# A change to a kernel

A Trainium2 kernel in Tile for eight cores. Each change is traced through the code before it is run; then its result is given, and at the end why.

## The reference

~~~python
import jax, jax.numpy as jnp
from jax import lax
import numpy as np
D_MODEL = 2048
BATCH = 1
SEQ = 256
DEPTH = 1
N_MEM = 256
EPS = 1e-5
D_MIX = D_MODEL
D_A = D_MIX // 2
D_B = D_MIX - D_A
CHUNK = 128
A_GROUPS = 8
A_GROUP_DIM = D_A // A_GROUPS
HEAD_DIM = 64
B_Q_HEADS = D_B // HEAD_DIM
B_KV_HEADS = 2
B_GROUP = B_Q_HEADS // B_KV_HEADS
WINDOW = 128
BLOCK = 128
X_HEADS = 4
X_HEAD_DIM = D_MODEL // X_HEADS
D_FF = 5632
IN_COLS = 2 * D_A + D_B + 2 * B_KV_HEADS * HEAD_DIM
NEG = -1e30
kernel_name = "hybrid_sgu_swa_sink_macaron_layer"
def rmsnorm(x, g):
    xf = x.astype(jnp.float32)
    y = xf * lax.rsqrt(jnp.mean(xf * xf, axis=-1, keepdims=True) + EPS)
    return (y * g.astype(jnp.float32)).astype(x.dtype)
def swiglu(x, w_gate, w_up, w_down):
    return (jax.nn.silu(x @ w_gate) * (x @ w_up)) @ w_down
def spatial_gating(z_uv, g_v, w_s, b_s):
    b, s, _ = z_uv.shape
    z = jax.nn.gelu(z_uv, approximate=False)
    u, v = z[..., :D_A], z[..., D_A:]
    v = rmsnorm(v, g_v)
    v = v.reshape(b, s // CHUNK, CHUNK, A_GROUPS, A_GROUP_DIM)
    causal = jnp.tril(jnp.ones((CHUNK, CHUNK), dtype=bool))
    ws = jnp.where(causal[None], w_s, jnp.zeros_like(w_s))
    sv = jnp.einsum('gts,bnsgc->bntgc', ws, v) + jnp.transpose(b_s)[None, None, :, :, None]
    return u * sv.reshape(b, s, D_A)
def window_attention_sinks(q, k, v, sinks):
    b, s, _ = q.shape
    nb = s // BLOCK
    q = q.reshape(b, nb, BLOCK, B_KV_HEADS, B_GROUP, HEAD_DIM)
    k = k.reshape(b, nb, BLOCK, B_KV_HEADS, HEAD_DIM)
    v = v.reshape(b, nb, BLOCK, B_KV_HEADS, HEAD_DIM)
    pad = ((0, 0), (1, 0), (0, 0), (0, 0), (0, 0))
    kk = jnp.concatenate([jnp.pad(k, pad)[:, :-1], k], axis=2)
    vv = jnp.concatenate([jnp.pad(v, pad)[:, :-1], v], axis=2)
    scores = jnp.einsum('bnqkgd,bnskd->bnkgqs', q, kk,
                        preferred_element_type=jnp.float32) * (HEAD_DIM ** -0.5)
    qpos = jnp.arange(BLOCK)[:, None] + BLOCK
    kpos = jnp.arange(2 * BLOCK)[None, :]
    diff = qpos - kpos
    band = (diff >= 0) & (diff < WINDOW)
    first = (jnp.arange(nb)[:, None, None] == 0) & (kpos[None] < BLOCK)
    mask = band[None] & ~first
    scores = jnp.where(mask[None, :, None, None], scores, NEG)
    sink = jnp.broadcast_to(
        sinks.astype(jnp.float32).reshape(1, 1, B_KV_HEADS, B_GROUP, 1, 1),
        scores.shape[:-1] + (1,))
    probs = jax.nn.softmax(jnp.concatenate([scores, sink], axis=-1), axis=-1)[..., :-1]
    out = jnp.einsum('bnkgqs,bnskd->bnqkgd', probs.astype(vv.dtype), vv)
    return out.reshape(b, s, D_B)
def cross_attention(hn, memn, w_q, w_kv, w_o):
    b, s, _ = hn.shape
    m = memn.shape[1]
    q = (hn @ w_q).reshape(b, s, X_HEADS, X_HEAD_DIM)
    kv = memn @ w_kv
    k = kv[..., :D_MODEL].reshape(b, m, X_HEADS, X_HEAD_DIM)
    v = kv[..., D_MODEL:].reshape(b, m, X_HEADS, X_HEAD_DIM)
    scores = jnp.einsum('bshd,bmhd->bhsm', q, k,
                        preferred_element_type=jnp.float32) * (X_HEAD_DIM ** -0.5)
    probs = jax.nn.softmax(scores, axis=-1).astype(v.dtype)
    out = jnp.einsum('bhsm,bmhd->bshd', probs, v).reshape(b, s, D_MODEL)
    return out @ w_o
def setup_float32(seed: int = 0) -> dict:
    key = jax.random.key(0)
    ks = jax.random.split(key, 32)
    L, D, F = DEPTH, D_MODEL, D_FF
    def nrm(k, shape, scale):
        return jax.random.normal(k, shape, dtype=jnp.float32) * scale
    def gain(k, shape):
        return 1.0 + 0.05 * jax.random.normal(k, shape, dtype=jnp.float32)
    return {
        "x": nrm(ks[0], (BATCH, SEQ, D), 1.0),
        "mem": nrm(ks[1], (BATCH, N_MEM, D), 1.0),
        "g_ffn1": gain(ks[2], (L, D)),
        "w1_gate": nrm(ks[3], (L, D, F), D ** -0.5),
        "w1_up": nrm(ks[4], (L, D, F), D ** -0.5),
        "w1_down": nrm(ks[5], (L, F, D), F ** -0.5),
        "g_mix": gain(ks[6], (L, D)),
        "w_in": nrm(ks[7], (L, D, IN_COLS), D ** -0.5),
        "g_v": gain(ks[8], (L, D_A)),
        "w_s": nrm(ks[9], (L, A_GROUPS, CHUNK, CHUNK), 0.5 * CHUNK ** -0.5),
        "b_s": 1.0 + 0.1 * jax.random.normal(ks[10], (L, A_GROUPS, CHUNK), dtype=jnp.float32),
        "sinks": nrm(ks[11], (L, B_Q_HEADS), 0.5),
        "g_a_out": gain(ks[12], (L, D_A)),
        "g_b_out": gain(ks[13], (L, D_B)),
        "w_out": nrm(ks[14], (L, D_MIX, D), D_MIX ** -0.5),
        "g_x": gain(ks[15], (L, D)),
        "g_mem": gain(ks[16], (L, D)),
        "w_xq": nrm(ks[17], (L, D, D), D ** -0.5),
        "w_xkv": nrm(ks[18], (L, D, 2 * D), D ** -0.5),
        "w_xo": nrm(ks[19], (L, D, D), D ** -0.5),
        "g_ffn2": gain(ks[20], (L, D)),
        "w2_gate": nrm(ks[21], (L, D, F), D ** -0.5),
        "w2_up": nrm(ks[22], (L, D, F), D ** -0.5),
        "w2_down": nrm(ks[23], (L, F, D), F ** -0.5),
        "g_final": gain(ks[24], (D,)),
    }
def reference_float32(x, mem, g_ffn1, w1_gate, w1_up, w1_down, g_mix, w_in, g_v, w_s, b_s,
              sinks, g_a_out, g_b_out, w_out, g_x, g_mem, w_xq, w_xkv, w_xo,
              g_ffn2, w2_gate, w2_up, w2_down, g_final):
    o_q = 2 * D_A
    o_k = o_q + D_B
    o_v = o_k + B_KV_HEADS * HEAD_DIM
    h = x
    for l in range(DEPTH):
        h = h + 0.5 * swiglu(rmsnorm(h, g_ffn1[l]), w1_gate[l], w1_up[l], w1_down[l])
        z = rmsnorm(h, g_mix[l]) @ w_in[l]
        y_a = spatial_gating(z[..., :o_q], g_v[l], w_s[l], b_s[l])
        y_b = window_attention_sinks(z[..., o_q:o_k], z[..., o_k:o_v], z[..., o_v:], sinks[l])
        y = jnp.concatenate([rmsnorm(y_a, g_a_out[l]), rmsnorm(y_b, g_b_out[l])], axis=-1)
        h = h + y @ w_out[l]
        h = h + cross_attention(rmsnorm(h, g_x[l]), rmsnorm(mem, g_mem[l]),
                                w_xq[l], w_xkv[l], w_xo[l])
        h = h + 0.5 * swiglu(rmsnorm(h, g_ffn2[l]), w2_gate[l], w2_up[l], w2_down[l])
    return rmsnorm(h, g_final)
_drawn_inputs = setup_float32
def setup_float32(seed=0):
    import zlib
    import numpy as np
    out = dict(_drawn_inputs(seed))
    spreads = {}
    factors = {'g_v': 7.448, 'sinks': 4.316, 'g_x': 8.0, 'g_mem': 8.0, 'g_ffn2': 3.952}
    for name, (base, spread) in spreads.items():
        noise = np.random.default_rng([zlib.crc32(name.encode()), seed]).standard_normal(out[name].shape)
        drawn = base * np.exp(spread * noise) if base else spread * noise
        out[name] = __import__('jax').numpy.asarray(drawn.astype(out[name].dtype))
    for name, factor in factors.items():
        out[name] = (out[name] * factor).astype(out[name].dtype)
    return out
def setup_inputs():
    return {k: jnp.asarray(v).astype(jnp.bfloat16) for k, v in setup_float32(0).items()}
def reference(**inputs):
    out = reference_float32(**{k: v.astype(jnp.float32) for k, v in inputs.items()})
    return jax.tree.map(lambda v: v.astype(jnp.bfloat16), out)
~~~

## The kernel

This version passes the check below. Parts that the changes do not touch are left out, as marked.

~~~python
import ml_dtypes
import numpy as np
import concourse.tile as tile
import concourse.bass as bass
from concourse import mybir
from concourse.masks import make_identity
BF = mybir.dt.bfloat16
FP = mybir.dt.float16
F32 = mybir.dt.float32
C8 = ("core_a", "core_b", "hbm")
C4 = ("core_a", "core_b")
AF = mybir.ActivationFunctionType
ALU = mybir.AluOpType
AX = mybir.AxisListType
ET = mybir.EngineType
G = [list(range(8))]
EPS = 1e-5
NEG = -1e30
def input_shard_spec():
    return {
        "w1_gate": (None, None, C8), "w1_up": (None, None, C8), "w1_down": (None, C8, None),
        "w2_gate": (None, None, C8), "w2_up": (None, None, C8), "w2_down": (None, None, C8),
        "w_out": (None, None, C8), "w_xo": (None, None, C8), "w_xq": (None, None, C4),
        "g_mem": (None, C8), "g_mix": (None, C8), "g_x": (None, C8), "g_ffn2": (None, C8),
        "g_v": (None, C8), "g_a_out": (None, C8), "g_b_out": (None, C8), "g_final": (C8,),
        "w_s": (None, C8, None, None), "b_s": (None, C8, None), "sinks": (None, C8),
    }
def _tables():
    q = np.arange(128)[:, None]
    k = np.arange(128)[None, :]
    prev = np.where(k > q, 0.0, NEG)
    own = np.where(k <= q, 0.0, NEG)
    tri = (k >= q).astype(np.float64)
    return np.concatenate([prev, own, tri], axis=1).astype(ml_dtypes.bfloat16)
class K:
    def __init__(self, tc, ins, outs):
        self.tc, self.nc, self.ins, self.out = tc, tc.nc, ins, outs[0]
    def ps(self, shape, dt=F32, name="bank"):
        return self.pp.tile(shape, dt, tag="b", name=name)
    def wload(self, out, in_):
        d = self.nc.sync.dma_start(out=out, in_=in_)
        q = self.wq
        if len(q) >= self.depth:
            self.tc.add_manual_dep(
                d.ins, q[-self.depth].ins.name,
                mybir.DependencyInfo(mybir.DependencyClass.Sync, mybir.DependencyReason.DATA),
                reason="queue depth")
        q.append(d)
        if self.gate is not None:
            self.tc.add_manual_dep(
                d.ins, self.gate.ins.name,
                mybir.DependencyInfo(mybir.DependencyClass.Sync, mybir.DependencyReason.DATA),
                reason="paced load")
            self.gate = None
        return d
    def preload(self, func):
        self.nc.scalar.activation(self.junk[:], self.nhalf[:, 0:1], func)
    def rs_col(self, ss, n, inv, name):
        nc = self.nc
        t = self.sm.tile([128, n], F32, name=name + "_t")
        nc.vector.tensor_scalar(out=t[:], in0=ss, scalar1=inv, scalar2=EPS, op0=ALU.mult, op1=ALU.add)
        r = self.sm.tile([128, n], F32, name=name)
        nc.gpsimd.tensor_tensor(out=r[:], in0=t[:], in1=self.nhalf[:, 0:n], op=ALU.pow)
        return r
    def diag(self, col, n, name):
        V = self.nc.vector
        hi = self.sm.tile([128, n], BF, name=name + "_h")
        V.tensor_copy(hi[:], col[:, 0:n])
        lo = self.sm.tile([128, n], F32, name=name + "_l")
        V.tensor_tensor(out=lo[:], in0=col[:, 0:n], in1=hi[:], op=ALU.subtract)
        d = self.tmp.tile([128, 2, n, 128], BF, tag="diag", name=name)
        for i in range(n):
            for x, c in ((0, col), (1, lo)):
                V.tensor_scalar(out=d[:, x, i], in0=self.identB[:], scalar1=c[:, i:i + 1], scalar2=None, op0=ALU.mult)
        return d
    def ones_mm(self, p, d):
        for x in range(2):
            self.nc.tensor.matmul(p, self.ones[:], d[:, x].rearrange("p a b -> p (a b)"), start=x == 0, stop=x == 1)
    def bcast(self, d, n, out):
        p = self.ps([128, n * 128])
        self.ones_mm(p[:], d)
        self.nc.vector.tensor_copy(out, p[:])
    def send(self, out, in_, pat="R p f -> S p R f", rearrange=False):
        cc = self.cc
        s = cc.sems[self.nsem]
        self.nsem += 1
        kw = {"rearrange": pat} if rearrange else {"repeat": pat}
        inc = cc.remote_dma_broadcast_einops(out, in_, remote_sem=s, **kw)
        return (s, inc, out)
    def recv(self, tok):
        s, inc, out = tok
        self.cc.wait_inc(s, inc, acquire=[out])
    FT = (320, 448, 576, 0, 128, 256)
    def load_gu(self, w, gate, up):
        g = gate[0].rearrange("(k p) f -> p k f", p=128)
        u = up[0].rearrange("(k p) f -> p k f", p=128)
        for a, b in self.gu_groups:
            self.wload(w[:, a:b, 1024:1408], g[:, a:b, 320:704])
            self.wload(w[:, a:b, 576:1024], u[:, a:b, 256:704])
            self.wload(w[:, a:b, 256:576], g[:, a:b, 0:320])
            self.wload(w[:, a:b, 0:256], u[:, a:b, 0:256])
    def gu_cols(self, j, x):
        f = self.FT[j]
        if x == 0:
            return f + 256 if f < 320 else f + 704
        return f if f < 256 else f + 320
    def load_down(self, wd, wdt, w, order):
        v = w[0].rearrange("(r f) c -> f r c", r=8)
        for j in order:
            if j < 5:
                self.wload(wd[:, :, j, :], v[self.FT[j]:self.FT[j] + 128])
            else:
                vt = w[0].rearrange("(r two f) c -> two f r c", two=2, r=4)
                for i in range(2):
                    self.wload(wdt[i * 64:(i + 1) * 64], vt[i, 256:320])
    def act_piece(self, gate, up, rows, rsb, dst):
        nc, tmp = self.nc, self.tmp
        t = tmp.tile([128, 256], F32, tag="gt", name="gt")
        nc.vector.tensor_tensor(out=t[0:rows], in0=gate, in1=rsb[0:rows], op=ALU.mult)
        s = tmp.tile([128, 256], F32, tag="gs", name="gs")
        nc.scalar.activation(s[0:rows], t[0:rows], AF.Silu)
        u = tmp.tile([128, 256], F32, tag="gup", name="gup")
        upr = rsb[128 - rows:128]
        nc.vector.tensor_tensor(out=u[0:rows], in0=up, in1=upr, op=ALU.mult)
        nc.vector.tensor_tensor(out=dst, in0=s[0:rows], in1=u[0:rows], op=ALU.mult)
    def gate_up(self, w, rhs, korder, rsb_fn, groups, mid=None, done=None, late=None):
        nc = self.nc
        rsb = None
        for pos, (js, split) in enumerate(groups):
            banks = {j: self.ps([128, 2, 256], name="gu") for j in js}
            def mm(j, ki):
                k = korder[ki]
                st, sp = ki == 0, ki == 15
                if j == 5:
                    return nc.tensor.matmul(banks[5][:, 0], w[:, k, 512:640], rhs(k), start=st, stop=sp)
                for x in range(2):
                    f = self.gu_cols(j, x)
                    i = nc.tensor.matmul(banks[j][:, x], w[:, k, f:f + 128], rhs(k), start=st and x == 0, stop=sp, skip_group_check=True)
                return i
            for ki in range(split):
                for j in js:
                    i = mm(j, ki)
                    if ki == 0 and j == js[0]:
                        self.first = i
                if pos == 0 and ki == 3 and mid is not None:
                    mid()
            for j in js:
                for ki in range(split, 16):
                    mm(j, ki)
                if rsb is None:
                    rsb = rsb_fn()
                if j == 2 and late is not None:
                    late()
                n = 64 if j == 5 else 128
                a = self.acts.tile([n, 256], FP, tag="act%d" % j, name="act")
                if j == 5:
                    self.act_piece(banks[5][0:64, 0], banks[5][64:128, 0], 64, rsb, a[:])
                else:
                    self.act_piece(banks[j][:, 0], banks[j][:, 1], 128, rsb, a[:])
                done(j, a)
    def down_steps(self, wd, wdt, order):
        for j in order:
            for r in range(8):
                if j < 5:
                    yield j, self.actall[j][:, r], wd[:, r, j]
                elif r < 4:
                    yield 5, self.actall[5][:, 2 * r], wdt[:, r]
    def warm_up(self, n, x):
        p = self.ps([128, 128], name="wu")
        for _ in range(n):
            self.nc.tensor.matmul(p[:], x, x, start=True, stop=True)
    def fill(self, ns):
        while ns > 0 and self.fillers:
            try:
                ns -= next(self.fillers[0])
            except StopIteration:
                self.fillers.pop(0)
    def build(self):
        tc, nc, ins = self.tc, self.nc, self.ins
        self.wq, self.depth, self.nsem = [], 6, 0
        self.fillers, self.post, self.gate, self.warm = [], [], None, 24
        self.gu_groups = [(0, 2), (2, 4), (4, 6), (6, 8), (8, 12), (12, 16)]
        tab_d = nc.inline_tensor(_tables(), name="ktab")
        big, sm, tmp, rb = self.big, self.sm, self.tmp, self.rb
        mm, V, S, P = nc.tensor.matmul, nc.vector, nc.scalar, nc.gpsimd
        W1 = big.tile([128, 16, 1408], BF, tag="gu", name="W1")
        WD1 = big.tile([128, 5, 2048], BF, tag="wd", name="WD1")
        WD1t = big.tile([64, 2048], BF, tag="wdt", name="WD1t")
        xT = big.tile([128, 16, 256], FP, tag="t8a", name="xT")
        xn = big.tile([128, 2, 2048], BF, tag="t8b", name="xn")
        win_t = big.tile([128, 16, 576], BF, tag="win", name="win_t")
        self.actall = [rb.tile([128, 8, 256], FP, name="actall%d" % j) for j in range(6)]
        H0 = [rb.tile([128, 8, 256], FP, name="H0%d" % i) for i in range(2)]
        H1 = [rb.tile([128, 8, 256], FP, name="H1%d" % i) for i in range(2)]
        ssma = rb.tile([128, 8, 2], F32, name="ssma")
        ss1a = [rb.tile([128, 8, 1], F32, name="ss1a%d" % i) for i in range(2)]
        ssva = [rb.tile([128, 8, 1], F32, name="ssva%d" % i) for i in range(2)]
        ssya = [rb.tile([128, 8, 2], F32, name="ssya%d" % i) for i in range(2)]
        ss2a = rb.tile([128, 8, 1], F32, name="ss2a")
        ss3a = rb.tile([128, 8, 2], F32, name="ss3a")
        ssfa = [rb.tile([128, 8, 1 + i], F32, name="ssfa%d" % i) for i in range(2)]
        shared = self.actall + H0 + H1 + ss1a + ssva + ssya + ssfa + [ss2a, ss3a, ssma]
        F, Pall = H0, H0[1][:, :, 0:256]
        Kall, Vall, parts, Mall = self.actall[2:4], self.actall[0:2], self.actall[0:2], self.actall[4:6]
        gsA = sm.tile([16, 128], BF, name="gsA")
        gsB = sm.tile([11, 128], BF, name="gsB")
        x = ins["x"][0]
        nc.gpsimd.dma_start(out=gsA[:], in_=ins["g_ffn1"].rearrange("a (k p) -> (a k) p", p=128))
        for c in range(2):
            nc.sync.dma_start(out=xn[:, 0, c * 1024:(c + 1) * 1024], in_=x[0:128, c * 1024:(c + 1) * 1024])
            nc.scalar.dma_start(out=xn[:, 1, c * 1024:(c + 1) * 1024], in_=x[128:256, c * 1024:(c + 1) * 1024])
        identF = sm.tile([128, 128], F32, name="identF")
        make_identity(nc, identF[:])
        identF = identF[:]
        identB = self.identB = sm.tile([128, 128], BF, name="identB")
        V.tensor_copy(identB[:], identF)
        identH = sm.tile([128, 128], FP, name="identH")
        V.tensor_copy(identH[:], identF)
        ident2 = sm.tile([128, 128], BF, name="ident2")
        ident2H = sm.tile([128, 128], FP, name="ident2H")
        self.ones = sm.tile([128, 128], BF, name="ones")
        P.memset(self.ones[:], 1.0)
        onesB = sm.tile([128, 1], BF, name="onesB")
        P.memset(onesB[:], 1.0)
        self.nhalf = sm.tile([128, 4], F32, name="nhalf")
        P.memset(self.nhalf[:], -0.5)
        self.junk = sm.tile([128, 1], F32, name="junk")
        self.preload(AF.Silu)
        self.load_gu(W1, ins["w1_gate"], ins["w1_up"])
        pid = nc.sync.partition_id()
        mo = sm.tile([128, 2, 256], BF, name="mo")
        self.wload(mo[:], ins["mem"][0].rearrange("(h p) f -> p h f", p=128)[:, :, bass.ds(pid * 256, 256)])
        xo = sm.tile([128, 2, 256], BF, name="xo")
        kvl = sm.tile([128, 2, 256], BF, tag="part", name="kvl")
        self.wload(kvl[:], ins["w_in"][0].rearrange("(k p) f -> p k f", p=128)[:, bass.ds(pid * 2, 2), 3072:3328])
        for r, n, nm in ((0, 2, "g_mem"), (2, 2, "g_mix"), (4, 2, "g_x"), (6, 2, "g_ffn2"), (8, 1, "g_v"), (9, 1, "g_a_out"), (10, 1, "g_b_out")):
            nc.gpsimd.dma_start(out=gsB[r:r + n], in_=ins[nm].rearrange("a (k p) -> (a k) p", p=128))
        wsn = sm.tile([128, 128], BF, name="wsn")
        nc.sync.dma_start(out=wsn[:], in_=ins["w_s"][0, 0])
        bsb = sm.tile([128, 128], BF, name="bsb")
        nc.sync.dma_start(out=bsb[:], in_=ins["b_s"][0].to_broadcast([128, 128]))
        gfb = sm.tile([128, 256], BF, name="gfb")
        sinkb = sm.tile([128, 2], BF, name="sinkb")
        nc.sync.dma_start(out=sinkb[:], in_=ins["sinks"][:, :].to_broadcast([128, 2]))
        tab = sm.tile([128, 384], BF, tag="tab", name="tab")
        nc.sync.dma_start(out=tab[:], in_=tab_d[:, :])
        wdv = ins["w1_down"][0]
        for j in range(5):
            self.wload(WD1[:, j], wdv[self.FT[j]:self.FT[j] + 128])
        self.wload(WD1t[:], wdv[256:320])
        win = ins["w_in"][0].rearrange("(k p) f -> p k f", p=128)
        zero = sm.tile([128, 128], BF, tag="rsmb", name="zero")
        V.memset(zero[:], 0.0)
        wu = self.ps([128, 128], name="wu")
        for _ in range(self.warm):
            mm(wu[:], zero[:], zero[:], start=True, stop=True)
        gT = sm.tile([128, 27], F32, name="gT")
        gp = self.ps([128, 16], BF)
        nc.tensor.transpose(gp[:], gsA[:], identB[0:16, 0:16])
        V.tensor_copy(gT[:, 0:16], gp[:])
        gmem, gmix, gx, gf2 = gT[:, 16:18], gT[:, 18:20], gT[:, 20:22], gT[:, 22:24]
        gv, ga, gb = gT[:, 24:25], gT[:, 25:26], gT[:, 26:27]
        def transposes(k0, on_act):
            p = self.ps([128, 4, 256], BF, name="tp")
            for kk in range(4):
                for h in range(2):
                    nc.tensor.transpose(p[:, kk, h * 128:(h + 1) * 128], xn[:, h, (k0 + kk) * 128:(k0 + kk + 1) * 128], identB[:])
            if not on_act:
                V.tensor_tensor(out=xT[:, k0:k0 + 4], in0=p[:], in1=gT[:, k0:k0 + 4].unsqueeze(2).to_broadcast([128, 4, 256]), op=ALU.mult)
            else:
                for kk in range(4):
                    S.activation(xT[:, k0 + kk], p[:, kk], AF.Copy, scale=gT[:, k0 + kk:k0 + kk + 1])
        for k0 in range(0, 16, 4):
            transposes(k0, k0 == 4)
        rs1b = sm.tile([128, 256], F32, tag="rsb", name="rs1b")
        wsT = sm.tile([128, 128], FP, name="wsT")
        maskS = sm.tile([128, 2, 257], BF, name="maskS")
        ssx = sm.tile([128, 2], F32, name="ssx")
        st = {}
        def mid1():
            for h in range(2):
                j1 = sm.tile([128, 2048], BF, tag="hgx", name="j1")
                S.activation(j1[:], xn[:, h], AF.Square, accum_out=ssx[:, h:h + 1])
            pidv = st["pidv"] = nc.vector.partition_id()
            V.tensor_copy(xo[:], xn[:, :, bass.ds(pidv * 256, 256)])
            st["d"] = self.diag(self.rs_col(ssx[:], 2, 1.0 / 2048, "rsx"), 2, "dx")
        mp = sm.tile([128, 2, 256], FP, tag="qT", name="mp")
        def rsb1():
            self.bcast(st["d"], 2, rs1b[:])
            return rs1b
        def prep():
            for t in (ident2, ident2H):
                V.tensor_scalar(out=t[:], in0=identF, scalar1=2.0, scalar2=None, op0=ALU.mult)
            gp2 = self.ps([128, 11], BF)
            nc.tensor.transpose(gp2[:], gsB[:], identB[0:11, 0:11])
            V.tensor_copy(gT[:, 16:27], gp2[:])
            V.tensor_scalar(out=gT[:, 18:20], in0=gT[:, 18:20], scalar1=0.5, scalar2=None, op0=ALU.mult)
            mop = self.ps([128, 2, 256], BF)
            for j in range(2):
                for h in range(2):
                    nc.tensor.transpose(mop[:, j, h * 128:(h + 1) * 128], mo[:, h, j * 128:(j + 1) * 128], identB[:])
            for j in range(2):
                V.tensor_scalar(out=mp[:, j], in0=mop[:, j], scalar1=gmem[:, j:j + 1], scalar2=None, op0=ALU.mult)
            ssm = sm.tile([128, 2], F32, name="ssm")
            for h in range(2):
                j2 = tmp.tile([128, 256], BF, tag="sq4", name="j2")
                S.activation(j2[:], mo[:, h], AF.Square, accum_out=ssm[:, h:h + 1])
            kst = big.tile([128, 8, 2, 128], BF, tag="t8b", name="kst")
            for hh in range(2):
                for c, f in ((0, 128 + 64 * hh), (64, 64 * hh)):
                    P.tensor_copy(kst[:, 4 * hh:4 * hh + 4, :, c:c + 64], kvl[:, :, f:f + 64].unsqueeze(1).to_broadcast([128, 4, 2, 64]))
            st["tkv"] = self.send(self.actall[5][:], kst[:].rearrange("p s k c -> p s (k c)").bitcast(FP), "R p S f -> S p R f", True)
            st["tsm"] = self.send(ssma[:], ssm[:])
            wp = self.ps([128, 128], BF)
            nc.tensor.transpose(wp[:], wsn[:], identB[:])
            V.tensor_tensor(out=wsT[:], in0=wp[:], in1=tab[:, 256:384], op=ALU.mult)
            for g in range(2):
                V.tensor_copy(maskS[:, g, 0:256], tab[:, 0:256])
                V.tensor_scalar(out=maskS[:, g, 256:257], in0=sinkb[:, g:g + 1], scalar1=8.0, scalar2=None, op0=ALU.mult)
        with tc.collective(replica_groups=G, shared_outs=[t[:] for t in shared], sems=47) as cc:
            self.cc = cc
            acts = {}
            self.gate_up(W1, lambda k: xT[:, k], list(range(16)), rsb1, [(range(6), 10)], mid1, acts.__setitem__, prep)
            self.depth = 3
            def load_win(dst, i, a):
                self.wload(win_t[:, a:a + 8, dst:dst + 128], win[:, a:a + 8, bass.ds(pid * 128 + 1024 * i, 128)])
            for a in range(0, 16, 8):
                load_win(128, 1, a)
            load_win(0, 0, 0)
            wxkv = W1[:, :, 0:512]
            xkv = ins["w_xkv"][0].rearrange("(k p) f -> p k f", p=128)
            wout = big.tile([128, 16, 256], BF, tag="t8a", name="wout")
            def load_xkv_part(i, a, n=2):
                for b in range(a, a + 4 * n, 4):
                    self.wload(wxkv[:, b:b + 4, i * 256:(i + 1) * 256], xkv[:, b:b + 4, bass.ds(pid * 256 + 2048 * i, 256)])
            load_xkv_part(0, 0, 1)
            def load_o(dst, nm):
                for a in range(0, 16, 4):
                    self.wload(dst[:, a:a + 4], ins[nm][0].rearrange("(k p) f -> p k f", p=128)[:, a:a + 4])
            h1 = sm.tile([128, 2, 256], F32, tag="hB", name="h1")
            hg1 = [sm.tile([128, 2, 128], FP, tag="hg", bufs=4, name="hg") for _ in range(2)]
            part = [sm.tile([128, 8, 256], FP, tag="hgx" if h else "part", name="part") for h in range(2)]
            t1, ts1, tpart, DS = {}, {}, {}, [{}, {}]
            def dmm(banks, h, b, k):
                w = WD1t[:, b * 512:(b + 1) * 512] if k == 5 else WD1[:, k, b * 512:(b + 1) * 512]
                a = acts[k][0:64] if k == 5 else acts[k]
                return mm(banks[b][:], a[:, h * 128:(h + 1) * 128], w, start=k == 0, stop=k == 5)
            def dsum(h):
                self.recv(tpart[h])
                T = [self.ps([128, 128], name="dnT") for _ in range(2)]
# ... lines 351 to 358 left out
                hT = DS[h]["hT"] = tmp.tile([128, 2, 128], FP, tag="hT", bufs=2, name="hT")
                sq = DS[h]["sq"] = tmp.tile([128, 2, 128], BF, tag="sqy", bufs=2, name="sq")
                DS[h]["T"] = T
                V.tensor_scalar(out=hT[:, 0], in0=T[0][:], scalar1=0.5, scalar2=None, op0=ALU.mult)
                for j in range(2):
                    S.activation(sq[:, j], T[j][:], AF.Square, scale=0.5)
                return last
            def dsumS(h):
                c = self.ps([128, 1], name="ssp")
                for j in range(2):
                    mm(c[:], DS[h]["sq"][:, j], onesB[:], start=j == 0, stop=j == 1)
                cs = sm.tile([128, 1], F32, tag="ssc", bufs=2, name="ssc")
                V.tensor_copy(cs[:], c[:])
                ts1[h] = self.send(ss1a[h][:], cs[:])
            def dsumE(h):
                V.tensor_scalar(out=DS[h]["hT"][:, 1], in0=DS[h]["T"][1][:], scalar1=0.5, scalar2=None, op0=ALU.mult)
            def dsumN(h):
                N = st["N"]
                for j in range(2):
                    nc.tensor.transpose(N[:, h, j], DS[h]["hT"][:, j], identH[:])
                S.copy(h1[:, h], N[:, h].rearrange("p a b -> p (a b)"))
            def down(h, hook=None):
# ... lines 381 to 395 left out
                for b in range(4):
                    self.lastmm = dmm(banks, h, b, 5)
                    dst = part[h][:, 2 * b:2 * b + 2].rearrange("p a b -> p (a b)")
                    if b % 2 == 0:
                        S.copy(dst, banks[b][:])
                    else:
                        V.tensor_copy(dst, banks[b][:])
                tpart[h] = self.send(parts[h][:], part[h][:], "R p S f -> S p R f", True)
# ... lines 404 to 413 left out
            rsmb = sm.tile([128, 256], F32, tag="rsmb", name="rsmb")
            def hook1(b):
                if b == -1:
                    self.gate = dsum(0)
                    load_win(320, 2, 8)
# ... lines 419 to 421 left out
            kvs = sm.tile([128, 4, 256], FP, name="kvs")
            zsb = [sm.tile([128, 3, 128], FP, name="zsb%d" % h) for h in range(2)]
            vs = [sm.tile([128, 64], FP, name="vs%d" % h) for h in range(2)]
            gu_ = [sm.tile([128, 128], FP, name="gu%d" % h) for h in range(2)]
            gvn = [sm.tile([128, 128], F32, name="gvn%d" % h) for h in range(2)]
            yg = [sm.tile([128, 2, 128], FP, tag="hg", bufs=4, name="yg") for _ in range(2)]
            D = [dict(), dict()]
            def win_v(h):
                self.recv(t1[h])
                zv = D[h]["zv"] = self.ps([128, 192], name="zv")
                for k in range(16):
                    if k == 1:
                        D[h]["first"] = last
                    last = mm(zv[:], H0[h][:, k // 2, (k % 2) * 128:(k % 2 + 1) * 128], win_t[:, k, 128:320], start=k == 0, stop=k == 15)
                return last
            def win_z(h, i):
                z = D[h][("zu", "zq", "zk")[i]] = self.ps([128, 128], name="z")
                z = z[:]
                c = (0, 320, 448)[i]
                for k in range(16):
                    if k == 1:
                        self.zfirst = last
                    last = mm(z, win_t[:, k, c:c + 128], H0[h][:, k // 2, (k % 2) * 128:(k % 2 + 1) * 128], start=k == 0, stop=k == 15)
                return last
            def rs1(h):
                self.recv(ts1[h])
                D[h]["r1"] = self.rs_sum(ss1a[h], 1, 2048, "r1%d" % h)
            def rs1d(h):
                D[h]["d1"] = self.diag(D[h]["r1"], 1, "d1")
            def rs1bc(h):
                r1b = D[h]["r1b"] = sm.tile([128, 128], F32, name="r1b%d" % h)
                p = D[h]["bc"] = self.ps([128, 2, 128], name="bc")
                self.ones_mm(p[:, 0], D[h]["d1"])
                V.tensor_copy(r1b[:], p[:, 0])
            def evac_v(h):
                zv, r1 = D[h]["zv"], D[h]["r1"]
                V.tensor_scalar(out=vs[h][:], in0=zv[:, 128:192], scalar1=r1[:, 0:1], scalar2=None, op0=ALU.mult)
                S.activation(gvn[h][:], zv[:, 0:128], AF.Gelu, scale=r1[:, 0:1])
                sqv = tmp.tile([128, 128], BF, tag="sqv", name="sqv")
                ssv = sm.tile([128, 1], F32, name="ssv%d" % h)
                S.activation(sqv[:], gvn[h][:], AF.Square, accum_out=ssv[:])
                D[h]["tsv"] = self.send(ssva[h][:], ssv[:])
            def evac_u(h):
                V.tensor_tensor(out=zsb[h][:, 0], in0=D[h]["zu"][:], in1=D[h]["r1b"][:], op=ALU.mult)
                S.activation(gu_[h][:], zsb[h][:, 0], AF.Gelu)
            def evac_qk(h, i):
                V.tensor_tensor(out=zsb[h][:, i], in0=D[h][("zu", "zq", "zk")[i]][:], in1=D[h]["r1b"][:], op=ALU.mult)
            def mask_mm(h):
                o = 0 if h else 128
                D[h]["sp"] = [self.ps([128, 257], name="sp") for _ in range(2)]
                for g in range(2):
                    self.lastmm = mm(D[h]["sp"][g][:, 0:257 - o], identB[:], maskS[:, g, o:257], start=True, stop=False, skip_group_check=True)
            def scores(h):
                last = None
                for g in range(2):
                    o = slice(g * 64, g * 64 + 64)
                    for b in range(h + 1):
                        last = mm(D[h]["sp"][g][:, b * 128:(b + 1) * 128], zsb[h][o, 1], zsb[b][o, 2], start=False, stop=b == h, skip_group_check=True)
                return last
            def softmax(h):
                n = 128 * (h + 1)
                sp = D[h]["sp"]
                mx = sm.tile([128, 2], F32, name="mx%d" % h)
                den = sm.tile([128, 2], F32, name="den%d" % h)
                pr = tmp.tile([128, 2, 257], F32, tag="pr", bufs=2, name="pr")
                pn = tmp.tile([128, 2, 256], FP, tag="pn", bufs=2, name="pn")
                for g in range(2):
                    V.tensor_reduce(out=mx[:, g:g + 1], in_=sp[g][:, 0:n + 1], axis=AX.X, op=ALU.max)
                    V.tensor_scalar(out=mx[:, g:g + 1], in0=mx[:, g:g + 1], scalar1=-0.125, scalar2=None, op0=ALU.mult)
                    S.activation(pr[:, g, 0:n + 1], sp[g][:, 0:n + 1], AF.Exp, scale=0.125, bias=mx[:, g:g + 1], accum_out=den[:, g:g + 1])
                D[h]["sm"] = (mx, den, pr, pn)
            def norm(h):
                n = 128 * (h + 1)
                mx, den, pr, pn = D[h]["sm"]
                V.reciprocal(den[:], den[:])
                for g in range(2):
                    V.tensor_scalar(out=pn[:, g, 0:n], in0=pr[:, g, 0:n], scalar1=den[:, g:g + 1], scalar2=None, op0=ALU.mult)
                D[h]["pn"] = pn
            def ptrans(h, on_act):
                last = None
                nb = h + 1
                pT = D[h]["pT"] = tmp.tile([128, 4, 128], FP, tag="pT", bufs=2, name="pT")
                for g in range(2):
# ... lines 505 to 507 left out
                    if on_act:
                        S.copy(pT[:, g * nb:g * nb + nb], pt[:])
                    else:
                        V.tensor_copy(pT[:, g * nb:g * nb + nb], pt[:])
                return last
            def av(h):
                nb = h + 1
                op = self.ps([128, 128], name="op")
                for g in range(2):
                    for b in range(nb):
                        last = mm(op[g * 64:(g + 1) * 64], vs[b][:], D[h]["pT"][:, g * nb + b], start=b == 0, stop=b == h)
                V.tensor_scalar(out=yg[h][:, 1], in0=op[:], scalar1=gb, scalar2=None, op0=ALU.mult)
                sq = D[h]["sq"] = tmp.tile([128, 2, 128], BF, tag="sqy", bufs=2, name="sqy")
                S.activation(sq[:, 1], op[:], AF.Square)
                return last
            def gate1(h):
                self.recv(D[h]["tsv"])
                rv = self.rs_sum(ssva[h], 1, 1024, "rv%d" % h)
                D[h]["rv"] = rv
            def gate1b(h):
                vn = D[h]["vn"] = tmp.tile([128, 128], FP, tag="vn", bufs=2, name="vn")
                V.tensor_scalar(out=vn[:], in0=gvn[h][:], scalar1=D[h]["rv"][:, 0:1], scalar2=None, op0=ALU.mult)
            def gate2(h):
                yp = self.ps([128, 128], name="yp")[:] if h else D[1]["bc"][:, 1]
                mm(yp, D[h]["vn"][:], wsT[:], start=True, stop=True)
                sv = tmp.tile([128, 128], F32, tag="sv", name="sv")
                V.scalar_tensor_tensor(out=sv[:], in0=yp, scalar=gv, in1=bsb[:], op0=ALU.mult, op1=ALU.add)
                V.scalar_tensor_tensor(out=yg[h][:, 0], in0=sv[:], scalar=ga, in1=gu_[h][:], op0=ALU.mult, op1=ALU.mult)
                D[h]["sv"] = sv
            def ysend(h):
                D[h]["ty"] = self.send(H1[h][:], yg[h][:].rearrange("p a b -> p (a b)"))
                sq = D[h]["sq"]
                ya = D[h]["ya"] = tmp.tile([128, 128], F32, tag="ya", bufs=2, name="ya")
                V.tensor_tensor(out=ya[:], in0=D[h]["sv"][:], in1=gu_[h][:], op=ALU.mult)
                S.activation(sq[:, 0], D[h]["ya"][:], AF.Square)
            def ssy(h):
                sp = self.ps([128, 2], name="ssyp")
                for i in range(2):
                    last = mm(sp[:, i:i + 1], D[h]["sq"][:, i], onesB[:], start=True, stop=True)
                t = sm.tile([128, 2], F32, name="ssy%d" % h)
                V.tensor_copy(t[:], sp[:])
                D[h]["tsy"] = self.send(ssya[h][:], t[:])
                return last
            W2 = W1
            w2gv, w2uv = [ins[n][0].rearrange("(r j p) f -> p j r f", p=128, j=2) for n in ("w2_gate", "w2_up")]
            def load_w2(parts, n):
                for j in range(2):
                    for a in (0, 4):
                        for lo, hi, v, c in parts:
                            yield self.wload(W2[:, 2 * a + j:2 * a + j + 7:2, lo:hi], v[:, j, a:a + 4, c:c + hi - lo])
            w2a = load_w2(((1024, 1408, w2gv, 320), (576, 1024, w2uv, 256)), 2)
            w2b = load_w2(((256, 576, w2gv, 0), (0, 256, w2uv, 0)), 2)
            h2T = sm.tile([128, 2, 256], FP, tag="hA", name="h2T")
            h2h = sm.tile([128, 2, 256], FP, tag="hg3", name="h2h")
            hgx = sm.tile([128, 2, 8, 128], FP, tag="hgx", name="hgx")
            ss2c = sm.tile([128, 8, 1], F32, name="ss2c")
            W = [dict(), dict()]
            def wo_mm(h, mid=None):
                self.recv(D[h]["ty"])
                wp = W[h]["wp"] = [self.ps([128, 256], name="wp") for _ in range(2)]
                for ab in range(2):
                    if ab and mid is not None:
                        mid()
                    if ab and h == 0:
                        self.wo1 = last
                    for r in range(8):
                        last = mm(wp[ab][:], H1[h][:, r, ab * 128:(ab + 1) * 128], wout[:, ab * 8 + r], start=r == 0, stop=r == 7)
                return last
            def wo_rs(h):
                self.recv(D[h]["tsy"])
                W[h]["ry"] = self.rs_sum(ssya[h], 2, 1024, "ry%d" % h)
            def wo_ev(h):
                wp, ry = W[h]["wp"], W[h]["ry"]
                t = W[h]["t"] = tmp.tile([128, 256], F32, tag="h4", bufs=2, name="h2t")
                V.scalar_tensor_tensor(out=t[:], in0=wp[0][:], scalar=ry[:, 0:1], in1=h1[:, h], op0=ALU.mult, op1=ALU.add)
                V.scalar_tensor_tensor(out=h2h[:, h], in0=wp[1][:], scalar=ry[:, 1:2], in1=t[:], op0=ALU.mult, op1=ALU.add)
            def wo_tr(h):
                hp = [self.ps([128, 128], FP, name="hp") for _ in range(2)]
                for j in range(2):
                    last = nc.tensor.transpose(hp[j][:], h2h[:, h, j * 128:(j + 1) * 128], identH[:])
                dst = [hgx[:, j].rearrange("p (s two) f -> p s two f", two=2)[:, :, h] for j in range(2)]
                V.tensor_scalar(out=dst[0], in0=hp[0][:].unsqueeze(1).to_broadcast([128, 4, 128]), scalar1=gx[:, 0:1], scalar2=None, op0=ALU.mult)
                S.activation(dst[1], hp[1][:].unsqueeze(1).to_broadcast([128, 4, 128]), AF.Copy, scale=gx[:, 1:2])
                W[h]["hp"] = hp
                return last
            def wo_ss(h):
                for j in range(2):
                    V.tensor_copy(h2T[:, j, h * 128:(h + 1) * 128], W[h]["hp"][j][:])
                sq = tmp.tile([128, 256], BF, tag="sq4", name="sq")
                c = sm.tile([128, 1], F32, tag="ssc", bufs=2, name="ssc")
                S.activation(sq[:], h2h[:, h], AF.Square, accum_out=c[:])
                V.tensor_copy(ss2c[:].rearrange("p (s two) f -> p s two f", two=2)[:, :, h, 0], c[:, 0:1].to_broadcast([128, 4]))
            tK, tV = {}, {}
            def kv(i):
# ... lines 602 to 609 left out
                def fin():
                    if i < 2:
                        tK[i] = self.send(Kall[i][:], kvs[:, i])
                    else:
                        tV[i - 2] = self.send(Vall[i - 2][:], kvs[:, i])
                self.post.append(fin)
            def flush():
                while self.post:
                    self.post.pop(0)()
            def vw():
                ps = {}
                for j in range(2):
                    self.recv(tV[j])
                    for mt, hd in [(mt, hd) for hd in range(4) for mt in range(2)] if j == 0 else [(mt, hd) for mt in range(2) for hd in range(4)]:
                            if j == 0 and hd % 2 == 0:
                                ps[mt, hd // 2] = self.ps([128, 2, 256], name="vwp")
# ... lines 626 to 663 left out
            wxq = big.tile([128, 16, 512], BF, tag="wd", name="wxq")
# ... lines 665 to 685 left out
            VW = big.tile([128, 8, 256], BF, tag="t8c", name="VW")
            self.fillers = [kv(i) for i in range(4)]
            self.fill(500)
            ptrans(0, True)
            softmax(1)
            self.fill(500)
            av(0)
            ysend(0)
            gate1(1)
            norm(1)
            gate1b(1)
            self.fill(900)
            self.gate = ssy(0)
            self.wload(wxq[:, 4:6], wxqv[:, 4:6])
            ptrans(1, False)
            self.fill(300)
            gate2(1)
            av(1)
            ysend(1)
            self.fill(1200)
            last = wo_mm(0, lambda: (wo_rs(0), ssy(1)))
            Kown = sm.tile([128, 2, 2, 256], FP, tag="part", name="Kown")
# ... lines 708 to 713 left out
            wo_rs(1)
            self.fill(200)
            wo_mm(1, lambda: wo_tr(0))
            wo_ev(1)
            while len(self.post) < 1:
                self.fill(1)
            wo_tr(1)
            tq = self.send(H0[0][:].rearrange("p r (j f) -> p r j f", j=2), hgx[:], "R p j S f -> S p R j f", True)
            wo_ss(0)
            wo_ss(1)
            ts2 = self.send(ss2a[:], ss2c[:], "R p S f -> S p R f", True)
            self.fill(1200)
            self.gate = self.lastmm
            self.fill(1e9)
            flush()
            self.depth = 4
            wxo = big.tile([128, 16, 256], BF, tag="win", name="wxo")
# ... lines 731 to 744 left out
            qT = sm.tile([128, 4, 128], FP, tag="qT", name="qT")
            self.recv(ts2)
            r2 = self.rs_sum(ss2a, 1, 2048, "r2")
            sc2 = sm.tile([128, 1], F32, name="sc2")
# ... lines 749 to 757 left out
            mx2 = sm.tile([128, 1], F32, name="mx2")
            V.tensor_reduce(out=mx2[:], in_=xs[:], axis=AX.X, op=ALU.max)
            nb2 = sm.tile([128, 1], F32, name="nb2")
            V.tensor_scalar(out=nb2[:], in0=mx2[:], scalar1=sc2[:, 0:1], scalar2=-1.0, op0=ALU.mult, op1=ALU.mult)
            pe2 = sm.tile([128, 256], FP, tag="pb2", name="pe2")
            dn2 = sm.tile([128, 1], F32, name="dn2")
# ... lines 764 to 766 left out
            dd = sm.tile([128, 128], FP, name="dd")
            V.tensor_scalar(out=dd[:], in0=identH[:], scalar1=dn2[:, 0:1], scalar2=None, op0=ALU.mult)
            self.fill(1800)
            pT2 = sm.tile([128, 2, 128], FP, name="pT2")
            tP = []
            for mt in range(2):
# ... lines 773 to 775 left out
                tP.append(self.send(Pall[:, :, mt * 128:(mt + 1) * 128], pT2[:, mt]))
            self.fill(700)
            self.gate = self.lastmm
            self.fill(1e9)
            for _ in range(2):
                next(w2a)
            h3h = sm.tile([128, 2, 256], FP, tag="pb2", name="h3h")
            hg3 = [sm.tile([128, 256], FP, tag="hg", bufs=4, name="hg3") for _ in range(2)]
            h3T = sm.tile([128, 2, 256], FP, tag="qT", name="h3T")
# ... lines 785 to 806 left out
            ss3 = sm.tile([128, 2], F32, name="ss3")
            for h in range(2):
                sq = tmp.tile([128, 256], BF, tag="sq4", name="sq")
# ... lines 810 to 814 left out
            for _ in w2b:
                pass
            nc.sync.dma_start(out=gfb[:], in_=ins["g_final"][:].unsqueeze(0).to_broadcast([128, 256]))
            WD2 = big.tile([128, 8, 5, 256], BF, tag="win", name="WD2")
            WD2t = big.tile([128, 4, 256], BF, tag="wdt", name="WD2t")
            for m in range(2):
                self.recv(t3[m])
            rs3b = sm.tile([128, 256], F32, tag="rsb", name="rs3b")
            def mid3():
                self.load_down(WD2, WD2t, ins["w2_down"], order)
                self.recv(ts3)
                st["d3"] = self.diag(self.rs_sum(ss3a, 2, 2048, "r3"), 2, "d3")
            def rsb3():
                self.bcast(st["d3"], 2, rs3b[:])
                return rs3b
            order = (0, 1, 2, 3, 4, 5)
            ko = [2 * r for r in range(8)] + [2 * r + 1 for r in range(8)]
            toks = {}
            def act_send(j, a):
                toks[j] = self.send(self.actall[j][0:64] if j == 5 else self.actall[j][:], a[:])
            self.gate_up(W2, lambda k: H1[k % 2][:, k // 2], ko, rsb3, [(range(3), 12), (range(3, 6), 8)], mid3, act_send)
            cut = 24
            steps = list(self.down_steps(WD2, WD2t, order))
            dn = [(h, lo, hi, self.ps([128, hi - lo], name="dn")) for h, lo, hi in ((0, 0, 256), (1, 0, 128), (1, 128, 256))]
            for h, lo, hi, d in dn:
                mm(d[:], ident2H[:], h3h[:, h, lo:hi], start=True, stop=False)
            for i, (j, a, w) in enumerate(steps[:cut]):
                if i % 8 == 0:
                    self.recv(toks[j])
                for h, lo, hi, d in dn:
                    mm(d[:], a[:, h * 128:(h + 1) * 128], w[:, lo:hi], start=False, stop=False)
            def run(d, lo, hi, h, j0, j1):
                for i, (j, a, w) in list(enumerate(steps))[j0:j1]:
                    mm(d[:], a[:, h * 128:(h + 1) * 128], w[:, lo:hi], start=False, stop=i == len(steps) - 1)
            n = len(steps)
# ... lines 850 to 861 left out
            ssf = [sm.tile([128, 1 + h], F32, name="ssf%d" % h) for h in range(2)]
            pay = [sm.tile([128, 256], FP, name="pay%d" % h) for h in range(2)]
            for c, (h, lo, hi, d) in enumerate(dn):
# ... lines 865 to 868 left out
                sq4 = tmp.tile([128, 256], BF, tag="sq4", name="sq4")
# ... lines 870 to 874 left out
            def finish(h, cuts):
                ob = big.tile([128, 8, 256], BF, tag="t8b" if h == 0 else "t8c", name="ob")
                for on_act, q, e in cuts:
                    if on_act:
                        S.activation(ob[:, q:e], F[h][:, q:e, 0:256], AF.Copy, scale=rf[h][:, 0:1])
                    else:
                        V.tensor_scalar(out=ob[:, q:e], in0=F[h][:, q:e, 0:256], scalar1=rf[h][:, 0:1], scalar2=None, op0=ALU.mult)
                    eng = nc.scalar if on_act else nc.sync
                    eng.dma_start(out=self.out[0, h * 128:(h + 1) * 128, q * 256:e * 256], in_=ob[:, q:e].rearrange("p a b -> p (a b)"))
            for h in range(2):
# ... lines 885 to 887 left out
                for t in tf[h]:
                    self.recv(t)
                finish(h, ((0, 0, 3), (0, 3, 6), (1, 6, 8)) if h else ((0, 0, 3), (0, 3, 6), (1, 6, 8)))
    def rs_sum(self, ssall, n, width, name):
        s = self.sm.tile([128, n], F32, name=name + "_s")
        src = ssall[:].rearrange("p r n -> p n r") if n > 1 else ssall[:].rearrange("p r n -> p (r n)")
        self.nc.vector.tensor_reduce(out=s[:], in_=src, axis=AX.X, op=ALU.add)
        return self.rs_col(s[:], n, 1.0 / width, name)
def kernel(tc, ins, outs):
    k = K(tc, ins, outs)
    with tc.sbuf_pool(name="big", bufs=1) as k.big, tc.sbuf_pool(name="sm", bufs=1) as k.sm, \
            tc.sbuf_pool(name="tmp", bufs=1) as k.tmp, tc.sbuf_pool(name="rb", bufs=1) as k.rb, \
            tc.psum_pool(name="pp", bufs=8) as k.pp:
        k.acts = k.sm
        with tc.manual_schedule():
            k.build()
~~~

## The check

Each version is built for the chip and then run in the instruction-level simulator with its race detector on. The run must end, and the outputs must be finite and agree with the reference within bounds. A version can fail by a data race, a semaphore race, a deadlock, NaN or inf, wrong values, a read of memory that it has not written, or a refusal by the build. The simulator fills memory that was never written with NaN and refuses most reads of bytes that still belong to an earlier tile. Tile gives a tile its slot at its first write; tiles of one tag take their slots in the order in which the code first writes them, while other ready work may be reordered; a deadlock over slots is found when the kernel is built. The race detector takes semaphore waits and drains, with what follows from them, as order. Queue order serves between TensorE's matmuls and transposes, except in the row-tile case below; on another engine it does not order a compute instruction's write after an earlier compute instruction's read, whatever the distance. It also counts as data races, when nothing orders them, two engines on one PSUM bank and 32-partition quadrant, reads included; two matmuls from different row tiles of one tiling mode into one bank and quadrant; and two Pool instructions in which different Q7 cores both read or both write the same 16 partitions, the cores being counted from each operand's start partition. A wait on an engine's compute instruction covers its earlier compute instructions. Most reads of SBUF or PSUM bytes last written under another tensor's name are refused, padding included.

## Change 1, to the kernel above

~~~diff
--- before.py
+++ after.py
@@ -71,7 +71,7 @@
         d = self.tmp.tile([128, 2, n, 128], BF, tag="diag", name=name)
         for i in range(n):
             for x, c in ((0, col), (1, lo)):
-                V.tensor_scalar(out=d[:, x, i], in0=self.identB[:], scalar1=c[:, i:i + 1], scalar2=None, op0=ALU.mult)
+                V.tensor_scalar(out=d[:, x, i], in0=self.zb[:] if x else self.identB[:], scalar1=c[:, i:i + 1], scalar2=None, op0=ALU.mult)
         return d
     def ones_mm(self, p, d):
         for x in range(2):
@@ -218,6 +218,8 @@
         V.tensor_copy(identH[:], identF)
         ident2 = sm.tile([128, 128], BF, name="ident2")
         ident2H = sm.tile([128, 128], FP, name="ident2H")
+        self.zb = sm.tile([128,128],BF,name='zb')
+        P.memset(self.zb[:], 0.0)
         self.ones = sm.tile([128, 128], BF, name="ones")
         P.memset(self.ones[:], 1.0)
         onesB = sm.tile([128, 1], BF, name="onesB")
~~~

### Trace

1. Hunk one, in `diag`: for `x == 1` the `in0` operand changes from `self.identB[:]` to `self.zb[:]`; output `d[:, 1, i]`, scalar `lo[:, i:i+1]`, shapes and the tag "diag" stay. Hunk two, in `build`: a new tile `zb`, [128,128] BF in pool `sm`, default tag, and a `P.memset(self.zb[:], 0.0)` before the memset of `ones`.

2. Who writes `zb` before its first read? The memset stands right after `ident2H` is declared. The first `diag` call that is printed is in `mid1`, `self.diag(self.rs_col(ssx[:], 2, ...), 2, "dx")`, reached from `gate_up`, after the memset in code order. The name `self.zb` is set on the same object that `diag` reads. The pool has bufs=1 and `zb` is the only tile of its tag, so no other tile takes over its slot. Tile derives the Pool-to-Vector dependency from the tile access and emits the semaphore. No unwritten read here.

3. Operand legality: `V.tensor_scalar` with a BF [128,128] SBUF `in0`, an F32 [128,1] pointer scalar and a BF output. `identB` has the same dtype, shape and memory as `zb`, and both start at partition 0. The tensor input and the scalar start in one quadrant. Legal. `memset` on Pool into SBUF is also among that engine's operations.

4. Pool neighbours: the memset of `zb` comes before those of `ones`, `onesB` and `nhalf`, each on other bytes. Two Pool instructions on disjoint tiles, core k on partitions 16k..16k+15 in both, give no cross-core overlap. Readers of `zb` only read, and nothing writes it again, so there is no write after read to order.

5. Space: `zb` takes 128 x 2 = 256 bytes per partition. The total cannot be formed from the print, since tiles in omitted lines count too. Growth is small. Does it overrun? Nothing printed shows a margin below 256 bytes, so this stays a small residual chance.

6. Values. `lo` is `col - hi`, finite. `d[:, 1, i]` becomes 0 * lo = 0. In `ones_mm` the two matmuls add ones.T @ d[:,0] and ones.T @ d[:,1]; the second now adds zeros. What did it add before? With `c = lo`, the BF diagonal of lo. And the first is `identB * col` rounded to BF on write, so it carries bf16(col), which is `hi`. So the sum was hi + bf16(lo), about 16 bits of precision, and is now hi alone: relative error at most 2^-9, about 0.2 percent, with bf16's 8-bit significand.

7. Where does that land? The printed `bcast` results are `rs1b` in FFN1 and `rs3b` in FFN2; `rs1bc` makes `r1b`, the row scale for u, q and k. Take a column r = 0.9985: the grid below 1 has spacing 2^-8 = 0.0039, so the worst error is 0.00195. For a given token the same factor multiplies the gate and up columns in `act_piece`, thus the FFN branch shifts by up to roughly 2 x 0.2 = 0.4 percent for that token, coherently over features.

8. Does that exceed the bounds? The reference output is rounded to bf16 itself, up to 0.2 percent per element. The kernel already holds many fp16 activations, and bf16 squares. FFN1 enters h with 0.5 and is added to x; an error of 0.4 percent on it is a fraction of a percent of h. FFN2 has `g_ffn2` scaled by 3.952, so gate and up are about four times larger, silu times up about sixteen times.

9. Attention: q and k scores shift by up to 0.4 percent; window scores after scaling are of order 1, with a few larger, so the exponent moves by about 0.01. The cross attention, with `g_x` and `g_mem` eightfold, has sharp scores of order 64 x 1. Its row scale `r2` feeds `sc2` from `rs_sum`, not printed as passing through `diag`; lines in between are left out. An upstream error in h of, say, 0.1 percent that is coherent per token is normalised away in part; the incoherent remainder perturbs scores near 64 by maybe 0.05. That is a change of 5 percent in some probabilities, diluted by the residual and by the final norm.

10. Is a failing tolerance stated? The check says only "within bounds". The sharpened gains suggest sensitivity, yet the fp16 rounding of 2^-11 and bf16 weights and `h` paths already in use sit near the same order. The dropped term is the `lo` correction, which evidently was put in for accuracy.

11. Synchronisation: instruction count, engines and semaphores of `diag` and `ones_mm` are unchanged; the dependence of `lo` on `hi` remains. No race or deadlock arises. NaN: zero times finite is zero, since `rs_col` yields finite values from a positive sum plus EPS.

12. Weighing: structure is sound; the riskiest new access is the read of `zb`, closed by `P.memset(self.zb[:], 0.0)`. The one real loss is precision of the row scales, at most 2^-9. A pass is forecast, wrong values being the chief alternative.

Verdict before the run: it passes the check (chance of passing: 66 in 100).

### Result

The version gave wrong values.

~~~text
AssertionError: relative error 4.835304e-02 > 2e-2
assert 0.04835303570687645 < 0.02
~~~

## Why change 1 failed

Another version passed the same check. Against the failing version (the hunks that bear on the fault; 4 others are left out):

~~~diff
--- before.py
+++ after.py
@@ -71,7 +62,7 @@
         d = self.tmp.tile([128, 2, n, 128], BF, tag="diag", name=name)
         for i in range(n):
             for x, c in ((0, col), (1, lo)):
-                V.tensor_scalar(out=d[:, x, i], in0=self.zb[:] if x else self.identB[:], scalar1=c[:, i:i + 1], scalar2=None, op0=ALU.mult)
+                V.tensor_scalar(out=d[:, x, i], in0=self.identB[:], scalar1=c[:, i:i + 1], scalar2=None, op0=ALU.mult)
         return d
     def ones_mm(self, p, d):
         for x in range(2):
@@ -218,8 +208,6 @@
         V.tensor_copy(identH[:], identF)
         ident2 = sm.tile([128, 128], BF, name="ident2")
         ident2H = sm.tile([128, 128], FP, name="ident2H")
-        self.zb = sm.tile([128,128],BF,name='zb')
-        P.memset(self.zb[:], 0.0)
         self.ones = sm.tile([128, 128], BF, name="ones")
         P.memset(self.ones[:], 1.0)
         onesB = sm.tile([128, 1], BF, name="onesB")
~~~

`diag` splits each row scale: matrix 0 is `identB` times `col`, rounded to BF; matrix 1 is `identB` times `lo`, the float32 remainder after `hi`. `ones_mm` adds the two, giving about 16 bits. With `self.zb[:] if x else self.identB[:]`, matrix 1 is zero, so every broadcast scale is plain bf16. The rule is arithmetic from the code: bf16 keeps 8 significant bits, so a scale may be off by up to 2^-8, about 0.39 percent.

The printed receivers are `rs1b`, `r1b` and `rs3b`. The message names no tensor. The likely amplifier is cross attention: `g_x` and `g_mem` are multiplied by 8, so logits have a spread near 64. The `[128, 256]` tile `rsmb` suggests that the memory's row scale is broadcast the same way, though its filling is left out. A per-key error of 0.39 percent on a logit near 180 moves it by 0.7, which changes a probability ratio by a factor of about 2. The result is 4.8e-2 against 2e-2.

The first hunk shown restores `in0=self.identB[:]` and the second removes `zb`; these lines then read as in the kernel that passed, so the term is back, a cure. A chip would suffer too: the zero product and the BF write are the kernel's own arithmetic. That is not run.

The trace in hindsight. Step 6 found the lost term but bounded it wrongly: "relative error at most 2^-9". In [0.5, 1) the spacing is 2^-8 and half of it is 2^-9 absolute, which near 0.5 is 2^-8 relative. Steps 7, 8, 9 and 12 carried the halved figure on: the "0.2 percent per element" of step 8 should be 0.39, and the "0.4 percent" for a window score, which takes both the q and the k scale, should be 0.78.

Step 9 went wrong next. It assumed an h error of "0.1 percent" and a score change of "maybe 0.05" without tracing, and called the effect diluted. It never asked whether keys receive a broadcast scale, although `rsmb` is printed with the same shape and dtype as `rs1b`. The factors 8.0 on `g_x` and `g_mem` showed how strongly a logit magnifies a scale error.

Step 10's claim that the roundings already in use "sit near the same order" fails as well: fp16's 2^-11 is 8 times smaller than 2^-8, and bf16 weights are shared with the reference, so they cost nothing. Step 10 noted that the `lo` term was there for accuracy, then set that aside. The synchronisation steps hold.

To carry over. When a change drops the low half of a hi/lo bf16 split, take 2^-8 as the relative error and multiply it by the size of any softmax logit that the scale can reach, using the input gains printed in the setup.
